# S5 token path rebuilt in channel-major layout with DRAM round trips, short-conv work moved off VectorE, PE kept in program order, prefetch depths retuned

A Trainium2 kernel in Tile, reviewed for correctness before it was run.

## The reference

~~~python
import jax
import jax.numpy as jnp
from jax import lax
import numpy as np
D_MODEL = 1024
BATCH = 1
SEQ = 1024
DEPTH = 1
SSM_WIDTH = D_MODEL // 2
SSM_GROUP = 16
SSM_GROUPS = SSM_WIDTH // SSM_GROUP
SSM_STATE = 64
DT_MIN = 1e-3
DT_MAX = 1e-1
CONV_CH = D_MODEL // 2
CONV_K = 3
HEAD_DIM = 64
N_HEADS = (D_MODEL // 2) // HEAD_DIM
N_KV_HEADS = 2
GQA = N_HEADS // N_KV_HEADS
ATTN_WIDTH = N_HEADS * HEAD_DIM
KV_WIDTH = N_KV_HEADS * HEAD_DIM
CMP_BLOCK = 32
SEL_BLOCK = 64
N_SELECT = 16
WINDOW = 512
CMP_HIDDEN = 256
Q_CHUNK = 64
FORCE_SCORE = 1e4
NSA_BRANCHES = 3
MIX_BRANCHES = 3
D_FF = -(-8 * D_MODEL // (3 * 256)) * 256
RMS_EPS = 1e-6
IN_WIDTH = SSM_WIDTH + 3 * CONV_CH + ATTN_WIDTH + 6 * KV_WIDTH + N_HEADS * NSA_BRANCHES + MIX_BRANCHES * D_MODEL
kernel_name = 'hybrid_s5_conv_nsa_gated_trunk'
def rms_norm(x, g):
    xf = x.astype(jnp.float32)
    y = xf * lax.rsqrt(jnp.mean(xf * xf, axis=-1, keepdims=True) + RMS_EPS)
    return (y * g.astype(jnp.float32)).astype(x.dtype)
def masked_softmax(s, mask):
    s = jnp.where(mask, s, -jnp.inf)
    m = jnp.max(s, axis=-1, keepdims=True)
    m = jnp.where(jnp.isfinite(m), m, 0.0)
    e = jnp.exp(s - m)
    return e / jnp.maximum(jnp.sum(e, axis=-1, keepdims=True), 1e-30)
def split_projection(z):
    sizes = ([SSM_WIDTH, CONV_CH, CONV_CH, CONV_CH, ATTN_WIDTH] + [KV_WIDTH] * 6
             + [N_HEADS * NSA_BRANCHES, MIX_BRANCHES * D_MODEL])
    return jnp.split(z, np.cumsum(sizes)[:-1].tolist(), axis=-1)
def s5_mixer(u, lam_re, lam_im, b_re, b_im, c_re, c_im, d_skip, log_dt, w_glu):
    bsz, seq, _ = u.shape
    f32 = jnp.float32
    uf = u.astype(f32).reshape(bsz, seq, SSM_GROUPS, SSM_GROUP)
    lam = lax.complex(lam_re.astype(f32), lam_im.astype(f32))
    dt = jnp.exp(log_dt.astype(f32))[:, None]
    lam_bar = jnp.exp(lam * dt)
    b = lax.complex(b_re.astype(f32), b_im.astype(f32))
    b_bar = ((lam_bar - 1.0) / lam)[..., None] * b
    c = lax.complex(c_re.astype(f32), c_im.astype(f32))
    bu = jnp.einsum('bsgh,gph->bsgp', uf.astype(jnp.complex64), b_bar)
    a = jnp.broadcast_to(lam_bar, bu.shape)
    def combine(left, right):
        a_l, b_l = left
        a_r, b_r = right
        return a_r * a_l, a_r * b_l + b_r
    _, states = lax.associative_scan(combine, (a, bu), axis=1)
    y = jnp.einsum('bsgp,ghp->bsgh', states, c).real + d_skip.astype(f32).reshape(SSM_GROUPS, SSM_GROUP) * uf
    y = jax.nn.gelu(y.reshape(bsz, seq, SSM_WIDTH)).astype(u.dtype)
    y_lin, y_gate = jnp.split(y @ w_glu, 2, axis=-1)
    return y_lin * jax.nn.sigmoid(y_gate)
def short_conv_mixer(xin, gate_b, gate_c, conv_w, w_out):
    z = gate_c * xin
    z = lax.conv_general_dilated(z, conv_w[:, None, :], window_strides=(1,), padding=[(CONV_K - 1, 0)],
                                 dimension_numbers=('NWC', 'WIO', 'NWC'), feature_group_count=CONV_CH)
    return (gate_b * z) @ w_out
def nsa_mixer(q, k_cmp, v_cmp, k_sel, v_sel, k_win, v_win, gate_logits,
              q_norm_g, k_norm_g, cmp_pe, cmp_w1, cmp_w2, w_o):
    bsz, seq, _ = q.shape
    f32 = jnp.float32
    scale = HEAD_DIM ** -0.5
    pos = jnp.arange(seq)
    def heads(t, n):
        return t.reshape(bsz, seq, n, HEAD_DIM)
    q = rms_norm(heads(q, N_HEADS), q_norm_g).reshape(bsz, seq, N_KV_HEADS, GQA, HEAD_DIM)
    n_cmp = seq // CMP_BLOCK
    def compress(t, which):
        blocks = heads(t, N_KV_HEADS).reshape(bsz, n_cmp, CMP_BLOCK, N_KV_HEADS, HEAD_DIM) + cmp_pe[which][:, None, :]
        blocks = blocks.transpose(0, 1, 3, 2, 4).reshape(bsz, n_cmp, N_KV_HEADS, CMP_BLOCK * HEAD_DIM)
        return jax.nn.gelu(blocks @ cmp_w1[which]) @ cmp_w2[which]
    kc = rms_norm(compress(k_cmp, 0), k_norm_g[0])
    vc = compress(v_cmp, 1)
    s = jnp.einsum('bqhgd,bchd->bhgqc', q, kc).astype(f32) * scale
    cmp_end = (jnp.arange(n_cmp) + 1) * CMP_BLOCK - 1
    p_cmp = masked_softmax(s, cmp_end[None, :] <= pos[:, None])
    o_cmp = jnp.einsum('bhgqc,bchd->bqhgd', p_cmp.astype(vc.dtype), vc)
    n_blocks = seq // SEL_BLOCK
    n_top = min(N_SELECT, n_blocks)
    imp = jnp.sum(p_cmp, axis=2).reshape(bsz, N_KV_HEADS, seq, n_blocks, SEL_BLOCK // CMP_BLOCK).sum(-1)
    blk = jnp.arange(n_blocks)[None, :]
    cur = (pos // SEL_BLOCK)[:, None]
    forced = (blk == 0) | (blk == cur) | (blk == cur - 1)
    visible = blk * SEL_BLOCK <= pos[:, None]
    imp = jnp.where(forced, FORCE_SCORE, jnp.where(visible, imp, -jnp.inf))
    _, sel_idx = lax.top_k(imp, n_top)
    ks_blocks = rms_norm(heads(k_sel, N_KV_HEADS), k_norm_g[1]).reshape(
        bsz, n_blocks, SEL_BLOCK, N_KV_HEADS, HEAD_DIM).transpose(0, 3, 1, 2, 4)
    vs_blocks = heads(v_sel, N_KV_HEADS).reshape(
        bsz, n_blocks, SEL_BLOCK, N_KV_HEADS, HEAD_DIM).transpose(0, 3, 1, 2, 4)
    pad = ((0, 0), (WINDOW, 0), (0, 0), (0, 0))
    kw_pad = jnp.pad(rms_norm(heads(k_win, N_KV_HEADS), k_norm_g[2]), pad)
    vw_pad = jnp.pad(heads(v_win, N_KV_HEADS), pad)
    b_ix = jnp.arange(bsz)[:, None, None, None]
    h_ix = jnp.arange(N_KV_HEADS)[None, :, None, None]
    n_sel_keys = n_top * SEL_BLOCK
    def query_chunk(c):
        start = c * Q_CHUNK
        t = start + jnp.arange(Q_CHUNK)
        qc = lax.dynamic_slice_in_dim(q, start, Q_CHUNK, axis=1)
        idx = lax.dynamic_slice_in_dim(sel_idx, start, Q_CHUNK, axis=2)
        kg = ks_blocks[b_ix, h_ix, idx].reshape(bsz, N_KV_HEADS, Q_CHUNK, n_sel_keys, HEAD_DIM)
        vg = vs_blocks[b_ix, h_ix, idx].reshape(bsz, N_KV_HEADS, Q_CHUNK, n_sel_keys, HEAD_DIM)
        key_pos = (idx[..., None] * SEL_BLOCK + jnp.arange(SEL_BLOCK)).reshape(bsz, N_KV_HEADS, Q_CHUNK, n_sel_keys)
        s_sel = jnp.einsum('bqhgd,bhqkd->bhgqk', qc, kg).astype(f32) * scale
        p_sel = masked_softmax(s_sel, (key_pos <= t[:, None])[:, :, None])
        o_sel = jnp.einsum('bhgqk,bhqkd->bqhgd', p_sel.astype(vg.dtype), vg)
        kwc = lax.dynamic_slice_in_dim(kw_pad, start, Q_CHUNK + WINDOW, axis=1)
        vwc = lax.dynamic_slice_in_dim(vw_pad, start, Q_CHUNK + WINDOW, axis=1)
        wpos = (start - WINDOW + jnp.arange(Q_CHUNK + WINDOW))[None, :]
        wmask = (wpos <= t[:, None]) & (wpos > t[:, None] - WINDOW) & (wpos >= 0)
        s_win = jnp.einsum('bqhgd,bkhd->bhgqk', qc, kwc).astype(f32) * scale
        p_win = masked_softmax(s_win, wmask)
        o_win = jnp.einsum('bhgqk,bkhd->bqhgd', p_win.astype(vwc.dtype), vwc)
        return o_sel, o_win
    o_sel, o_win = lax.map(query_chunk, jnp.arange(seq // Q_CHUNK))
    def unchunk(o):
        return jnp.moveaxis(o, 0, 1).reshape(bsz, seq, N_KV_HEADS, GQA, HEAD_DIM)
    g = jax.nn.sigmoid(gate_logits.astype(f32)).reshape(bsz, seq, N_KV_HEADS, GQA, NSA_BRANCHES).astype(q.dtype)
    o = g[..., 0:1] * o_cmp + g[..., 1:2] * unchunk(o_sel) + g[..., 2:3] * unchunk(o_win)
    return o.reshape(bsz, seq, ATTN_WIDTH) @ w_o
def setup_inputs(seed: int = 0) -> dict:
    key = jax.random.key(seed)
    ks = jax.random.split(key, 24)
    f32 = jnp.float32
    nl, G, P, H = DEPTH, SSM_GROUPS, SSM_STATE, SSM_GROUP
    def nrm(k, shape, scale):
        return scale * jax.random.normal(k, shape, f32)
    return {
        'x': nrm(ks[0], (BATCH, SEQ, D_MODEL), 1.0),
        'mix_norm_g': 1.0 + nrm(ks[1], (nl, D_MODEL), 0.02),
        'w_in': nrm(ks[2], (nl, D_MODEL, IN_WIDTH), D_MODEL ** -0.5),
        'ssm_lam_re': -0.5 + nrm(ks[3], (nl, G, P), 0.01),
        'ssm_lam_im': jnp.pi * jnp.arange(P, dtype=f32) + nrm(ks[4], (nl, G, P), 0.01),
        'ssm_b_re': nrm(ks[5], (nl, G, P, H), (2 * H) ** -0.5),
        'ssm_b_im': nrm(ks[6], (nl, G, P, H), (2 * H) ** -0.5),
        'ssm_c_re': nrm(ks[7], (nl, G, H, P), 0.5 ** 0.5),
        'ssm_c_im': nrm(ks[8], (nl, G, H, P), 0.5 ** 0.5),
        'ssm_d': nrm(ks[9], (nl, SSM_WIDTH), 1.0),
        'ssm_log_dt': jax.random.uniform(ks[10], (nl, G), f32, float(np.log(DT_MIN)), float(np.log(DT_MAX))),
        'ssm_w_glu': nrm(ks[11], (nl, SSM_WIDTH, 2 * D_MODEL), SSM_WIDTH ** -0.5),
        'conv_w': nrm(ks[12], (nl, CONV_K, CONV_CH), CONV_K ** -0.5),
        'conv_w_out': nrm(ks[13], (nl, CONV_CH, D_MODEL), CONV_CH ** -0.5),
        'q_norm_g': 1.0 + nrm(ks[14], (nl, HEAD_DIM), 0.02),
        'k_norm_g': 1.0 + nrm(ks[15], (nl, NSA_BRANCHES, HEAD_DIM), 0.02),
        'cmp_pe': nrm(ks[16], (nl, 2, CMP_BLOCK, HEAD_DIM), 0.1),
        'cmp_w1': nrm(ks[17], (nl, 2, CMP_BLOCK * HEAD_DIM, CMP_HIDDEN), (CMP_BLOCK * HEAD_DIM) ** -0.5),
        'cmp_w2': nrm(ks[18], (nl, 2, CMP_HIDDEN, HEAD_DIM), CMP_HIDDEN ** -0.5),
        'nsa_w_o': nrm(ks[19], (nl, ATTN_WIDTH, D_MODEL), ATTN_WIDTH ** -0.5),
        'w_out': nrm(ks[20], (nl, D_MODEL, D_MODEL), D_MODEL ** -0.5),
        'ffn_norm_g': 1.0 + nrm(ks[21], (nl, D_MODEL), 0.02),
        'ffn_w_gate_up': nrm(ks[22], (nl, D_MODEL, 2 * D_FF), D_MODEL ** -0.5),
        'ffn_w_down': nrm(ks[23], (nl, D_FF, D_MODEL), D_FF ** -0.5),
    }
def reference(x, mix_norm_g, w_in, ssm_lam_re, ssm_lam_im, ssm_b_re, ssm_b_im, ssm_c_re, ssm_c_im,
              ssm_d, ssm_log_dt, ssm_w_glu, conv_w, conv_w_out, q_norm_g, k_norm_g, cmp_pe, cmp_w1,
              cmp_w2, nsa_w_o, w_out, ffn_norm_g, ffn_w_gate_up, ffn_w_down):
    bsz, seq, _ = x.shape
    for i in range(DEPTH):
        h = rms_norm(x, mix_norm_g[i])
        (u, c_b, c_c, c_x, q, k_c, v_c, k_s, v_s, k_w, v_w, nsa_gates, mix_gates) = split_projection(h @ w_in[i])
        y_ssm = s5_mixer(u, ssm_lam_re[i], ssm_lam_im[i], ssm_b_re[i], ssm_b_im[i], ssm_c_re[i], ssm_c_im[i],
                         ssm_d[i], ssm_log_dt[i], ssm_w_glu[i])
        y_conv = short_conv_mixer(c_x, c_b, c_c, conv_w[i], conv_w_out[i])
        y_attn = nsa_mixer(q, k_c, v_c, k_s, v_s, k_w, v_w, nsa_gates, q_norm_g[i], k_norm_g[i],
                           cmp_pe[i], cmp_w1[i], cmp_w2[i], nsa_w_o[i])
        gates = jax.nn.sigmoid(mix_gates.astype(jnp.float32)).astype(x.dtype).reshape(bsz, seq, MIX_BRANCHES, D_MODEL)
        mixed = gates[:, :, 0] * y_ssm + gates[:, :, 1] * y_conv + gates[:, :, 2] * y_attn
        x = x + mixed @ w_out[i]
        h = rms_norm(x, ffn_norm_g[i])
        f_gate, f_up = jnp.split(h @ ffn_w_gate_up[i], 2, axis=-1)
        x = x + (jax.nn.silu(f_gate) * f_up) @ ffn_w_down[i]
    return x
_drawn_inputs = setup_inputs
def setup_inputs(seed=0):
    import zlib
    import numpy as np
    out = dict(_drawn_inputs(seed))
    spreads = {}
    factors = {'mix_norm_g': 2.788,
     'ssm_lam_re': 200.0,
     'q_norm_g': 23.174,
     'k_norm_g': 23.972,
     'cmp_pe': 10.303,
     'ffn_norm_g': 11.93,
     'ssm_lam_im': 37.272,
     'ssm_b_re': 50.728,
     'ssm_b_im': 50.808,
     'ssm_c_re': 50.056,
     'ssm_c_im': 50.088,
     'ssm_log_dt': 38.408}
    for name, (base, spread) in spreads.items():
        noise = np.random.default_rng([zlib.crc32(name.encode()), seed]).standard_normal(out[name].shape)
        drawn = base * np.exp(spread * noise) if base else spread * noise
        out[name] = jnp.asarray(drawn.astype(out[name].dtype))
    for name, factor in factors.items():
        out[name] = (out[name] * factor).astype(out[name].dtype)
    return out
~~~

## The kernel before

This version passed the check below.

Parts that the change does not touch are left out, as marked.

~~~python
from contextlib import ExitStack
import concourse.bass as bass
import concourse.tile as tile
from concourse import mybir
from concourse._compat import with_exitstack
from concourse.masks import make_identity
F32 = mybir.dt.float32
F32R = mybir.dt.float32r
I32 = mybir.dt.int32
AF = mybir.ActivationFunctionType
OP = mybir.AluOpType
AX = mybir.AxisListType
P = 128
S = 1024
D = 1024
NT = S // P
KD = D // P
HALF = 512
EPS = 1e-6
BIG = 1e30
C_U, C_B, C_C, C_X, C_Q = 0, 512, 1024, 1536, 2048
C_KC, C_VC, C_KS, C_VS, C_KW, C_VW, C_NG, C_MG = 2560, 2688, 2816, 2944, 3072, 3200, 3328, 3352
D_FF = 2816
NF = D_FF // P
R_CW, R_LR, R_PE, R_LI, R_QG, R_KG, R_DT = 16, 28, 44, 76, 92, 93, 96
N_ROWS = 112
class Trunk:
    def __init__(self, ctx, tc, ins, out):
        self.ctx, self.tc, self.nc = ctx, tc, tc.nc
        self.i, self.out = ins, out
        self.pool = ctx.enter_context(tc.tile_pool(name="pages", bufs=1))
        self.psum = ctx.enter_context(tc.tile_pool(name="psum", bufs=1, space=bass.MemoryType.PSUM))
        self.dram = ctx.enter_context(tc.tile_pool(name="spill", bufs=1, space=bass.MemoryType.DRAM))
    N_PAGES = 44
    N_HALF = 14
    def page(self, name, dt=F32):
        return self.pool.tile([P, 1024], dt, tag="pg", name=name, bufs=self.N_PAGES)
    def half(self, name, dt=F32):
        return self.pool.tile([P, 512], dt, tag="hp", name=name, bufs=self.N_HALF)
    def const(self, name, shape, dt=F32):
        return self.pool.tile(shape, dt, tag=name, name=name, bufs=1)
    def acc(self, name="acc"):
        return self.psum.tile([P, 512], F32, tag="bank", name=name, bufs=4)
    def wide(self, name="wide"):
        return self.psum.tile([P, 1024], F32, tag="wide", name=name, bufs=2)
    def split(self, hi, lo, src):
        self.nc.scalar.activation(hi, src, AF.Copy)
        self.nc.vector.tensor_tensor(lo, src, hi.bitcast(F32), op=OP.subtract)
    def split_scaled(self, hi, lo, src, g):
        self.nc.scalar.activation(hi, src, AF.Identity, scale=g)
        self.nc.vector.scalar_tensor_tensor(lo, src, g, hi.bitcast(F32), op0=OP.mult, op1=OP.subtract)
# ... lines 52 to 56 left out
    AHEAD = 2
    LOOK = 1
# ... lines 59 to 65 left out
    def _split(self, n):
# ... lines 67 to 74 left out
        for m in range(n + 1, n + self.AHEAD + 1):
            self._fetch(m)
    def weights(self, key=None):
        n = self.at
        assert self.specs[n].key == key, (n, self.specs[n].key, key)
# ... lines 80 to 84 left out
        return r
    def cols(self, w, k0, nk, c0, nc_, key=None):
        def f(t):
            return [(t[:, :nk * nc_].rearrange("p (k c) -> p k c", k=nk),
                     w[k0 * P:(k0 + nk) * P, c0:c0 + nc_].rearrange("(k p) c -> p k c", p=P))]
        f.used, f.key = nk * nc_, key
        return f
    def prod(self, out, w, m, ks, start=True, stop=True):
        hi, lo = w
        mh, ml = m
        n = len(ks)
        for j, k in enumerate(ks):
# ... lines 97 to 101 left out
            yield
    def run(self, g):
        for _ in g:
            pass
    def fill(self, n):
        if self.filler is None:
            return
# ... lines 109 to 114 left out
    filler = None
    def drain(self):
        if self.filler is not None:
            self.run(self.filler)
# ... lines 119 to 198 left out
    def kv_rows(self):
# ... lines 200 to 205 left out
        W = [self.weights() for _ in range(5)]
        A, B = (W[0], W[2]), (W[1], W[3], W[4])
# ... lines 208 to 262 left out
    def q_rows(self):
        nc = self.nc
        W = [self.weights() for _ in range(4)]
        self.q, self.ssq = [], self.const("ssq", [P, NT, 8])
        for t in range(NT):
# ... lines 268 to 278 left out
            for _ in range(2):
                next(self.side, None)
    def block(self, w, m, ks, evac):
        wh = lambda k: w[0][:, k * P:(k + 1) * P]
        wl = lambda k: w[1][:, k * P:(k + 1) * P]
# ... lines 284 to 288 left out
    def cmp_rows(self, half):
# ... lines 290 to 294 left out
        for which in range(2):
            A = self.cA[which]
# ... lines 297 to 445 left out
    def scores(self, t, kv, pair, br):
# ... lines 447 to 481 left out
        yield True
    def scale(self, unit=None):
        while self.unscaled and (unit is None or any(x[0] == unit for x in self.unscaled)):
            _, p, r = self.unscaled.pop(0)
# ... lines 486 to 488 left out
    def small(self):
        return self.pool.tile([P, 8], F32, tag="small", name="small", bufs=6)
    def chunk(self, unit, c):
        nc = self.nc
        (t, kv, pair, br), ph, nb, b0 = unit
# ... lines 494 to 540 left out
    def attention(self):
        self.spill_o = [self.dram.tile([P, 1024], F32, tag=f"so{a}", name=f"so{a}") for a in range(4)]
# ... lines 543 to 548 left out
        DEEP = 2
        def ahead(n):
            if n < len(units) and units[n][0] not in seen:
                seen.add(units[n][0])
                pcs[units[n][0]] = self.cmp_scores(units[n][0])
            for m in range(n + 1):
                if m < len(units) and next(gens[m], None):
                    self.pace(4)
                    return
        for _ in range(2 * (DEEP - 1)):
            ahead(DEEP - 2)
        self.cmp_flip(first)
        self.fill(16)
        for n, u in enumerate(units):
            t, kv, pair, br = u
            self.t = t
            while u not in self.scored:
                ahead(n)
            unit = (u,) + self.scored.pop(u)
            self.scale(u)
            if (kv, pair, br) == (1, 1, 1) and t + 1 < NT:
                self.cmp_flip(pcs.pop(t + 1))
                self.pace(4)
            if (kv, pair, br) == (0, 0, 1) and t + 1 < NT:
                self.q_stack(t + 1)
            if (pair, br) == (0, 0):
                self.flush()
                self.o = self.acc()
            todo = 2
            for c in range(0, unit[2], 2):
                if todo:
                    ahead(n + DEEP)
                    todo -= 1
                self.chunk(unit, c)
                if c == 0 and (pair, br) == (0, 0):
                    self.cmp_out(kv)
            while todo:
# ... lines 586 to 588 left out
    FR = (1.2, 0.8, 0.6, 0.52, 0.46, 0.44, 0.43, 0.42)
    def gates(self):
        nc = self.nc
        self.spill_g = [[self.dram.tile([P, 1024], F32, tag=f"sg{b}_{d}", name=f"sg{b}_{d}") for d in range(KD)]
                        for b in range(3)]
        for b in range(3):
            for d in range(KD):
                w = self.weights("g")
                def evac(half, s, ps):
                    o = self.half("tg")
                    nc.scalar.activation(o, ps, AF.Tanh, scale=0.5)
                    nc.sync.dma_start(self.spill_g[b][d][:, s], o)
                yield from self.block(w, (self.hh, self.hl), range(KD), evac)
    def u_rows(self):
        nc = self.nc
        W = [self.weights() for _ in range(4)]
        self.UN = [self.page("UN") for _ in range(4)]
        self.tab = {}
        def ahead():
            yield from self.s5_phases()
            yield from self.s5_tables(0, self.tab)
        steps = ahead()
        spill = self.dram.tile([S, HALF], F32, tag="su", name="su")
        for t in range(NT):
            ps = self.acc()
            tok = slice(t * P, (t + 1) * P)
            yield from self.prod(ps, (lambda k: self.hh[k][:, tok], lambda k: self.hl[k][:, tok]),
                                 (lambda k: W[k // 2][0][:, (k % 2) * 512:(k % 2) * 512 + 512],
                                  lambda k: W[k // 2][1][:, (k % 2) * 512:(k % 2) * 512 + 512]), range(KD))
            u = self.half("u")
            nc.scalar.activation(u, ps, AF.Copy)
            nc.sync.dma_start(spill[tok], u)
            for _ in range(8):
                next(steps, None)
        chunk = spill.rearrange("(n j) c -> j n c", j=8)
        for q in range(4):
            for k in range(8):
                nc.sync.dma_start(self.UN[q][:, k * P:(k + 1) * P], chunk[7 - k][:, q * P:(q + 1) * P])
        self.run(steps)
    def conv_rows(self):
        nc = self.nc
        self.cv, self.gp, self.gn_at = [], {}, 0
        for c in range(4):
            if c == 3:
                self.gate_fetch(0)
                self.gate_fetch(1)
            cb, cy, cv = self.page("cb"), self.page("cy"), self.page("cv")
            z = self.page("z")
            def evac_c(half, s, ps):
                nc.scalar.activation(cb[:, s], ps, AF.Copy)
            def evac_x(half, s, ps):
                nc.vector.tensor_tensor(z[:, s], ps, cb[:, s], op=OP.mult)
                if half == 0:
                    return
                w = [self.par[:, R_CW + k * 4 + c:R_CW + k * 4 + c + 1] for k in range(3)]
                nc.vector.tensor_scalar(cy, z, w[2], None, op0=OP.mult)
                nc.vector.scalar_tensor_tensor(cy[:, 1:], z[:, :1023], w[1], cy[:, 1:], op0=OP.mult, op1=OP.add)
                nc.vector.scalar_tensor_tensor(cy[:, 2:], z[:, :1022], w[0], cy[:, 2:], op0=OP.mult, op1=OP.add)
            def evac_b(half, s, ps):
                nc.vector.tensor_tensor(cv[:, s], ps, cy[:, s], op=OP.mult)
            for evac in (evac_c, evac_x, evac_b):
                yield from self.block(self.weights(), (self.hh, self.hl), range(KD), evac)
            self.cv.append(self.halves(cv))
    def cmul(self, eng, o, a, b, t, conj=False):
        (orr, oi), (ar, ai), (br, bi) = o, a, b
        eng.tensor_tensor(t[0], ar, br, op=OP.mult)
        eng.tensor_tensor(t[1], ai, bi, op=OP.mult)
        eng.tensor_tensor(orr, t[0], t[1], op=OP.subtract)
        eng.tensor_tensor(t[0], ar, bi, op=OP.mult)
        eng.tensor_tensor(t[1], ai, br, op=OP.mult)
        eng.tensor_tensor(oi, t[0], t[1], op=OP.add)
    def unit(self, eng, z, t):
        eng.tensor_tensor(t[0], z[0], z[0], op=OP.mult)
        eng.tensor_tensor(t[1], z[1], z[1], op=OP.mult)
        eng.tensor_tensor(t[0], t[0], t[1], op=OP.add)
# ... lines 664 to 666 left out
    def s5_setup(self):
        nc, i = self.nc, self.i
        v = nc.vector
        N = 16
# ... lines 671 to 727 left out
        LP = self.LP
# ... lines 729 to 814 left out
    def s5_tables(self, q, out):
        nc = self.nc
        v = nc.vector
        A = slice(4 * q, 4 * q + 4)
# ... lines 819 to 826 left out
        def powers(out, base, nk, neg):
# ... lines 828 to 845 left out
            yield
        yield from powers(cr, self.Cc, 9, True)
        bp = self.page("bp").rearrange("p (c a k h) -> p c a k h", c=2, a=4, k=8)
        yield from powers([bp[:, 0], bp[:, 1]], self.Bb, 8, False)
        ep = self.page("ep").rearrange("p (c a n) -> p c a n", c=2, a=4)
        v.tensor_copy(ep[:, :, :, 0:32], self.e32[:, :, A])
        yield
        for n in (5, 6):
            yield from self.turn((ep[:, 0], ep[:, 1]), n, A, t)
        out[q] = bp, cr, bb, ep
    def s5_carry(self, cr):
        cp = self.page("cp").rearrange("p (a g c) -> p a g c", a=4, g=2)
        for c in range(2):
            for g in range(2):
                self.nc.sync.dma_start(cp[c * 64:(c + 1) * 64, :, g].rearrange("p a (d h) -> p a d h", h=16),
                                       cr[c][g * 64:g * 64 + 64, :, 1:9])
        return cp
    def s5_kernel(self, q, cr, bb):
        nc = self.nc
        M = self.page("M").rearrange("p (a g c) -> p a g c", a=4, g=2)
        ps = self.acc()
        for a in range(4):
            for c in range(2):
                nc.tensor.matmul(ps[:32, a * P:(a + 1) * P], bb[:, c, a].rearrange("p g h -> p (g h)"),
                                 cr[c][:, a, 0:8].rearrange("p d h -> p (d h)"), start=c == 0, stop=c == 1)
        kz = self.page("kz")[:32, :960].rearrange("p (a c) -> p a c", a=4)
        nc.gpsimd.memset(kz[:, :, 0:112], 0.0)
        nc.scalar.activation(kz[:, :, 112:240], ps[:32].rearrange("p (a c) -> p a c", a=4), AF.Copy)
        dd = self.half("dd")[:32, :64].rearrange("p (a h) -> p a h", a=4)
        nc.vector.tensor_tensor(dd, self.eye2[:, None, :].to_broadcast([32, 4, 16]),
                                self.dT[:, 4 * q:4 * q + 4, None].to_broadcast([32, 4, 16]), op=OP.mult)
        nc.vector.tensor_tensor(kz[:, :, 112:128], kz[:, :, 112:128], dd, op=OP.add)
        for k in range(8):
            for g in range(2):
                nc.sync.dma_start(M[k * 16:(k + 1) * 16, :, g], kz[g * 16:(g + 1) * 16, :, k * 16:k * 16 + P])
        self.fill(self.F5)
        return M
    def s5_inputs(self, q, bp):
        nc = self.nc
        B = self.page("Bm").rearrange("p (a g c s) -> p a g c s", a=4, g=2, c=2)
        ps = self.wide()
        for j in range(4):
            for c in range(2):
                nc.tensor.transpose(ps[:, (j * 2 + c) * P:(j * 2 + c + 1) * P],
                                    bp[:, c, j].rearrange("p k h -> p (k h)"), self.ident)
        for c in range(2):
            nc.scalar.activation(B[:, :, :, c], ps.rearrange("p (j c g s) -> p c j g s", j=4, c=2, g=2)[:, c], AF.Copy)
        self.fill(2 * self.F5)
        return B
    def s5_order(self, q):
        self.ug[q] = self.page("UG")
        self.nc.scalar.activation(self.ug[q].rearrange("p (g k h) -> p g k h", g=8, k=8),
                                  self.UN[q].rearrange("p (k g h) -> p g k h", k=8, g=8), AF.Copy)
    def s5_tokens(self, q):
        nc = self.nc
        U = self.page("UT").rearrange("p (g n) -> p g n", g=8)
        un = self.ug.pop(q)
        ps = self.wide()
        for g in range(8):
            nc.tensor.transpose(ps[:, g * P:(g + 1) * P], un[:, g * P:(g + 1) * P], self.ident)
        nc.scalar.activation(U.rearrange("p g n -> p (g n)"), ps, AF.Copy)
        self.fill(2 * self.F5)
        return U
    def s5_scan(self, q, U, B, ep):
        nc = self.nc
        v = nc.vector
        V = self.page("V5").rearrange("p (c a n) -> p c a n", c=2, a=4)
        ps = self.wide()
        for j in range(8):
            nc.tensor.matmul(ps[:, j * P:(j + 1) * P], B[:, j // 2, j % 2].rearrange("p c s -> p (c s)"), U[:, j],
                             start=True, stop=True)
        pv = ps.rearrange("p (a g n) -> p g a n", a=4, g=2)
        for g in range(2):
            for c in range(2):
                o = V[g * 64:(g + 1) * 64, c]
                if c:
                    nc.scalar.activation(o, pv[c * 64:(c + 1) * 64, g], AF.Copy)
                else:
                    nc.vector.tensor_copy(o, pv[c * 64:(c + 1) * 64, g])
        self.fill(2 * self.F5)
        f = lambda x: x.rearrange("p a n -> p (a n)")
        vr, vi, ec, es = f(V[:, 0]), f(V[:, 1]), f(ep[:, 0]), f(ep[:, 1])
        t = [self.half("m5") for _ in range(3)]
        a, b = self.half("a5"), self.half("b5")
        for o, z, x0, x1, op in ((b, t[2], vi, vr, OP.subtract), (a, t[0], vr, vi, OP.add)):
# ... lines 931 to 936 left out
            for j in range(4):
                s = slice(j * P, (j + 1) * P)
                v.tensor_tensor_scan(o[:, s], self.mag8[:, 4 * q + j:4 * q + j + 1].to_broadcast([P, P]), z[:, s], 0.0,
                                     op0=OP.mult, op1=OP.add)
                if j % 2:
                    self.beat()
        X = self.page("X5").rearrange("p (a g n) -> p a g n", a=4, g=2)
        nc.gpsimd.memset(X[:, :, :, 0:1], 0.0)
        w = lambda x: x.rearrange("p (a n) -> p a n", a=4)[:, :, 0:127]
        ec, es = ep[:, 0, :, 0:127], ep[:, 1, :, 0:127]
        for c, x0, x1, op in ((0, a, b, OP.subtract), (1, b, a, OP.add)):
            v.tensor_tensor(w(t[0]), w(x0), ec, op=OP.mult)
            self.beat()
            v.tensor_tensor(w(t[1]), w(x1), es, op=OP.mult)
            self.beat()
            for g in range(2):
                pr = slice(g * 64, g * 64 + 64)
                v.tensor_tensor(X[c * 64:(c + 1) * 64, :, g, 1:], w(t[0])[pr], w(t[1])[pr], op=op)
                self.beat()
        return X
    def s5_out(self, q, U, M, X, cp):
        nc = self.nc
        Y = self.page("YN").rearrange("p (t g h) -> p t g h", t=8, g=8)
        ps = self.wide()
        for half in range(2):
            b = ps[:, half * 512:half * 512 + 512]
            for j in range(4):
                nc.tensor.matmul(b[:, j * P:(j + 1) * P], U[:, half * 4 + j], M[:, half * 2 + j // 2, j % 2],
                                 start=j == 0, stop=False, skip_group_check=True)
            for j in range(4):
                a, g = half * 2 + j // 2, j % 2
                nc.tensor.matmul(b[:, j * P:(j + 1) * P], X[:, a, g], cp[:, a, g], start=False, stop=j == 3,
                                 skip_group_check=True)
            self.fill(self.F5)
        nc.scalar.activation(Y.rearrange("p t g h -> p g t h"), ps.rearrange("p (g t h) -> p g t h", g=8, t=8),
                             AF.Gelu_apprx_tanh)
        self.fill(self.F5)
        yT = self.page("yT")
        ps = self.wide()
        for t in range(8):
            nc.tensor.transpose(ps[:, t * P:(t + 1) * P], Y[:, t].rearrange("p g h -> p (g h)"), self.ident)
        nc.scalar.activation(yT.rearrange("p (n t) -> p t n", t=8), ps.rearrange("p (t n) -> p t n", t=8), AF.Copy)
        self.fill(self.F5)
        self.yT.append(self.halves(yT))
    F5, F5S = 8, 16
    F5B = 3
    def beat(self):
        self.fill(self.F5B)
    def s5(self):
        self.yT, self.ug = [], {}
        tab = self.tab
        for q in range(4):
            bp, cr, bb, ep = tab.pop(q)
            M = self.s5_kernel(q, cr, bb)
            if q == 0:
                self.s5_order(0)
            cp = self.s5_carry(cr)
            U = self.s5_tokens(q)
            B = self.s5_inputs(q, bp)
            if q < 3:
                self.s5_order(q + 1)
            self.F5B = 3 if q < 3 else 5
            X = self.s5_scan(q, U, B, ep)
            if q < 3:
                for _ in self.s5_tables(q + 1, tab):
                    self.beat()
            self.fill(self.F5S)
            self.s5_out(q, U, M, X, cp)
    def halves(self, x):
        hi = self.page("mhi", F32R)
        lo = self.page("mlo", F32R)
        self.split(hi, lo, x)
        return hi, lo
    def gate_fetch(self, n):
        if n == self.gn_at < 3 * KD:
            self.gn_at += 1
            self.gp[n] = t = self.page("gp")
            self.nc.sync.dma_start(t, self.spill_g[(n // KD + 1) % 3][n % KD])
    def gate_page(self, b, d):
        n = (b - 1) % 3 * KD + d
        for m in range(n, n + 3):
            self.gate_fetch(m)
        return self.gp.pop(n)
    def mix_plain(self, branch, src, first, beside=None):
        nc = self.nc
        m = list(zip(*src))
        if first:
            self.m = [self.page("m") for _ in range(KD)]
        for d in range(KD):
            if d % 2 == 0:
                w = self.weights()
            g = self.gate_page(branch, d)
            wd = lambda x: (lambda k: x[:, k * 256 + (d % 2) * P:k * 256 + (d % 2) * P + P])
            for half in range(2):
                s = slice(half * HALF, half * HALF + HALF)
                ps = self.acc()
                yield from self.prod(ps, (wd(w[0]), wd(w[1])),
                                     (lambda k: m[0][k][:, s], lambda k: m[1][k][:, s]), range(4))
                o = self.m[d] if first else g
                nc.vector.scalar_tensor_tensor(o[:, s], g[:, s], 1.0, ps, op0=OP.add, op1=OP.mult)
            if beside:
                beside(d)
            if not first:
                nc.vector.tensor_tensor(self.m[d], self.m[d], g, op=OP.add)
    def mix_ssm(self):
        nc = self.nc
        m = list(zip(*self.yT))
        self.left = []
        for d in range(KD):
            w = self.weights()
            g = self.gate_page(0, d)
            if 3 <= d < 7:
# ... lines 1049 to 1052 left out
            for z in (1, 0):
                wd = lambda x: (lambda k: x[:, z * 512 + k * P:z * 512 + k * P + P])
                for half in range(2):
                    s = slice(half * HALF, half * HALF + HALF)
                    ps = self.acc()
                    yield from self.prod(ps, (wd(w[0]), wd(w[1])),
                                         (lambda k: m[0][k][:, s], lambda k: m[1][k][:, s]), range(4))
                    if z:
                        nc.scalar.activation(tg[:, s], ps, AF.Tanh, scale=0.5)
                    else:
                        nc.vector.scalar_tensor_tensor(tg[:, s], tg[:, s], 1.0, ps, op0=OP.add, op1=OP.mult)
            nc.vector.scalar_tensor_tensor(tg, g, 1.0, tg, op0=OP.add, op1=OP.mult)
            nc.vector.scalar_tensor_tensor(tg, tg, 0.5, self.m[d], op0=OP.mult, op1=OP.add)
            self.left_sums(d, tg)
    OUT = (1, 2, 5, 6, 3, 7, 4)
    def left_sums(self, d, tg):
        v, i = self.nc.vector, d // 2
        p = self.page("L", F32R)
        self.split(p[:, :512], p[:, 512:], tg[:, :512])
        if d % 2 == 0:
            self.left.append({"tg": tg, 1: p})
            return
        r = self.left[i]
# ... lines 1076 to 1114 left out
    def out_rows(self):
# ... lines 1116 to 1118 left out
        self.spill_x = self.dram.tile([S, D], F32, tag="sx", name="sx")
        up = self.ffn_up()
        seq, parts = self.out_seq, {}
        def load(t):
            x2[t] = self.page("x2")
            nc.sync.dma_start(x2[t], self.i["x"][0, t * P:(t + 1) * P, :])
        def split(n):
            if n >= len(seq) or n in parts:
                return
# ... lines 1128 to 1152 left out
        INTO = {1: ((0, 0),), 2: ((0, 0),), 5: ((1, 1),), 6: ((0, 1),), 3: ((0, 1),), 7: ((1, 1),), 4: ((1, 0),)}
# ... lines 1154 to 1249 left out
    ORDER = (1, 5, 2, 6, 7, 4, 3)
    RIGHT = {1: "11", 2: "21", 3: "22", 4: "T4", 5: "T1", 6: "T2", 7: "T3"}
    def ffn_up(self):
# ... lines 1253 to 1255 left out
        self.spill_a = {p: self.dram.tile([D_FF // 2, HALF], F32, tag=f"sa{p}", name=f"sa{p}") for p in self.ORDER}
        N = 3
# ... lines 1258 to 1274 left out
        def operand(n):
            if n >= len(flat) or flat[n] in ops:
                return
            i, z, p = flat[n]
            g = i, z, int(i >= N or i > 0 and p not in (1, 2))
            if g[2] == 0 and p == 2 and i < N - 2:
                fetch(groups.index(g) + 4)
            elif p == 5:
                fetch(max(groups.index(g) + 2, 2 * N + z))
            lo, hi = raw[g]
            a11, a21, a12, a22 = lo[:, :, 0], lo[:, :, 1], hi[:, :, 0], hi[:, :, 1]
            cut = lambda x: x.rearrange("p (k c) -> p k c", k=4)
            if p in (1, 2, 4):
                src = {1: a11, 2: a12, 4: a22}[p]
            else:
                src = cut(self.half("S"))
                x, y, op = {5: (a21, a22, OP.add), 6: (sums.get((i, z, 5)), a11, OP.subtract),
                            7: (a11, a21, OP.subtract), 3: (a12, sums.get((i, z, 6)), OP.subtract)}[p]
# ... lines 1293 to 1295 left out
            t = self.page("A", F32R)
            self.split(cut(t[:, :512]), cut(t[:, 512:]), src)
            ops[flat[n]] = t
        def finish(i, z, c, src, half, row):
# ... lines 1300 to 1308 left out
        def left(i):
            a11, a12, a21, a22 = (st.pop(("sg", i, half, row)) for half in range(2) for row in range(2))
            e = nc.gpsimd
            for p, o, x, y, op in ((5, a22, a21, a22, OP.add), (7, a21, a11, a21, OP.subtract),
                                   (6, a11, a22, a11, OP.subtract), (3, a12, a12, a11, OP.subtract)):
                e.tensor_tensor(o, x, y, op=op)
                nc.sync.dma_start(self.spill_a[p][i * P:(i + 1) * P], o)
            for row in range(2):
                st.pop(("sgp", i, row))
        def place(i, z, half, row):
            if z:
                return self.half("c")
            k = ("sgp", i, row)
            if k not in st:
                st[k] = self.page("sg")
            return st[k][:, half * HALF:half * HALF + HALF]
        for n in range(4):
            fetch(n)
        yield
        for n in range(3):
            operand(n)
        yield
        for n, (i, z, p) in enumerate(flat):
            if n in (3, 6, 9, 12):
                yield
            if n == len(flat) - 5:
                self.down = self.ffn_down()
                next(self.down)
            for m in range(n, n + 4):
                operand(m)
            g = st.setdefault((i, z), {})
            if p == 1:
                g["X"], g["p1"] = self.acc(), self.half("p1")
            elif p == 5:
                w = self.wide()
                g["W"], g["Z"] = w[:, :512], w[:, 512:]
            elif p == 6:
                g["Y"] = self.acc()
            ps = g[{1: "X", 2: "X", 5: "W", 3: "W", 7: "Z", 4: "Z", 6: "Y"}[p]]
            A = ops[flat[n]]
            ops[flat[n]] = True
            B = self.B[self.RIGHT[p]]
            for k in range(4):
                s = slice(k * P, (k + 1) * P)
                s2 = slice(512 + k * P, 512 + (k + 1) * P)
                b = B[k]
                for j, (x, y) in enumerate(((A[:, s], b[:, :512]), (A[:, s], b[:, 512:]), (A[:, s2], b[:, :512]))):
                    nc.tensor.matmul(ps, x, y, start=p in (1, 5, 6, 7) and k + j == 0, stop=k == 3 and j == 2,
                                     skip_group_check=True)
            if p == 1:
                nc.scalar.activation(g["p1"], ps, AF.Copy)
            elif p == 2:
                finish(i, z, None if z else place(i, z, 0, 0), ps, 0, 0)
            elif p == 6:
                g["U2"] = self.half("U2")
# ... lines 1364 to 1374 left out
            elif p == 3:
                c = place(i, z, 1, 0)
                v.tensor_tensor(c, g["U2"], ps, op=OP.add)
                finish(i, z, c, c, 1, 0)
                st.pop((i, z))
                if z:
                    left(i)
    DOWN = (1, 5, 6, 3, 7, 2, 4)
    INTO = {1: (0, 0), 5: (1, 1), 6: (0, 1), 3: (0, 1), 7: (1, 1), 2: (0, 0), 4: (1, 0)}
    def ffn_down(self):
        nc = self.nc
        dn = self.i["ffn_w_down"][0]
        NI = NF // 2
# ... lines 1388 to 1406 left out
        def follow(p, i):
            if p in (1, 5, 6, 2):
# ... lines 1409 to 1412 left out
                nc.vector.tensor_tensor(o, a, b, op=OP.subtract)
        def split(n):
            if n < len(seq) and n not in parts:
                fetch(n)
# ... lines 1417 to 1425 left out
        yield
        first = [self.acc() for _ in range(4)]
        second = None
        x2, held = {}, {}
        for n, (p, i) in enumerate(seq):
            chain = p in (1, 6, 7, 4)
            if i == 0 and p in (5, 2):
                second = []
                for _ in range(2):
                    a = self.wide()
                    second += [a[:, :512], a[:, 512:]]
            if p in (6, 3) and i >= NI - 5 and i < NI - 1:
                h, t = int(p == 3), i - NI + 5
                x2[h, t] = x = self.page("x2")
                nc.sync.dma_start(x, self.spill_x[(h * 4 + t) * P:(h * 4 + t + 1) * P, :])
            if p in (7, 2) and i >= NI - 5 and i < NI - 1:
                h, c = self.INTO[p]
                t = i - NI + 5
                o = x2[h, t][:, c * 512:c * 512 + 512]
                nc.vector.tensor_tensor(o, o, held[p, t], op=OP.add)
            for m in range(n, n + 3):
                split(m)
            act, w = parts.pop(n)
            for t in range(4):
                ps = (first if chain else second)[t]
                for j, (x, y) in enumerate(((0, 0), (0, 1), (1, 0))):
                    nc.tensor.matmul(ps, act[:, x * 512 + t * P:x * 512 + (t + 1) * P], w[:, y * 512:y * 512 + 512],
                                     start=i == 0 and j == 0 and p in (1, 5, 2), stop=i == NI - 1 and j == 2,
                                     skip_group_check=True)
                if i < NI - 1:
                    continue
                h, c = self.INTO[p]
                if p in (1, 5):
                    if t % 2 == 0:
                        two = self.page("held")
                    held[{1: 2, 5: 7}[p], t] = o = two[:, t % 2 * 512:t % 2 * 512 + 512]
                    nc.scalar.activation(o, ps, AF.Copy)
                    continue
                cs = slice(c * 512, c * 512 + 512)
                o = x2[h, t][:, cs]
                nc.vector.tensor_tensor(o, o, ps, op=OP.add)
                if p in (3, 7, 2, 4):
                    nc.sync.dma_start(self.out[0, (h * 4 + t) * P:(h * 4 + t + 1) * P, cs], o)
    def weight_list(self):
        i = self.i
        w = i["w_in"][0]
        ks = [self.cols(w, 4 * a, 4, C_KS, 256) for a in range(2)]
        kw = [self.cols(w, 3 * b, min(3, KD - 3 * b), C_KW, 280) for b in range(3)]
        L = [ks[0], kw[0], ks[1], kw[1], kw[2]]
        L += [self.cols(w, 0, KD, C_KC, P), self.cols(w, 0, KD, C_VC, P)]
        L += [self.cols(w, 2 * a, 2, C_Q, 512) for a in range(4)]
        w1 = [self.cols(i["cmp_w1"][0, n // 4], 4 * (n % 4), 4, 0, 256, "w1") for n in range(8)]
        g = [self.cols(w, 0, KD, C_MG + n * P, P, "g") for n in range(24)]
        L += g[:2] + w1[:3] + g[2:3] + w1[3:7] + g[3:4] + w1[7:] + g[4:]
        L += [self.cols(w, 2 * a, 2, C_U, 512) for a in range(4)]
        for c in range(4):
            L += [self.cols(w, 0, KD, c0 + c * P, P) for c0 in (C_C, C_X, C_B)]
        for m in (i["conv_w_out"][0], i["nsa_w_o"][0]):
            L += [self.cols(m, 0, 4, d * 256, 256) for d in range(4)]
        gl = i["ssm_w_glu"][0]
        def glu(d):
            def f(t):
                v = t.rearrange("p (z k c) -> p z k c", z=2, k=4)
                return [(v[:, z], gl[:, z * D + d * P:z * D + d * P + P].rearrange("(k p) c -> p k c", p=P))
                        for z in range(2)]
            f.used, f.key = 1024, None
            return f
        L += [glu(d) for d in range(KD)]
        return L
@with_exitstack
def trunk_kernel(ctx, tc, ins, out):
# ... lines 1497 to 1499 left out
    k.constants()
    k.AHEAD, k.LOOK = 0, 0
    k.stream(k.weight_list())
    params = k.parameters()
    for n in range(2):
        k._fetch(n)
    xs.append(k.load_x(1))
    for n in range(2, 5):
        k._fetch(n)
    for t in range(2, 5):
        xs.append(k.load_x(t))
    next(params)
    for t in range(5, NT):
        xs.append(k.load_x(t))
    for n in range(5, 7):
        k._fetch(n)
    ss = k.const("ssx", [P, NT])
    k.hh = [k.page("hh", F32R) for _ in range(KD)]
    k.hl = [k.page("hl", F32R) for _ in range(KD)]
    def norm(t):
        k.square_sum(xs[t], ss[:, t:t + 1])
# ... lines 1521 to 1529 left out
    for t in k.kv_rows():
        if t + 1 < NT:
            k.h_block(t + 1, xn)
        if t + 2 < NT:
            xn = norm(t + 2)
        if t == 4:
            k.run(params)
        if t == 6:
            for n in range(5, 7):
                k._split(n)
            for n in range(7, 11):
                k._fetch(n)
    k.AHEAD, k.LOOK = 2, 1
    k.masks()
    k.run(k.cmp_rows(0))
    for n in range(7, 11):
        k._split(n)
    k.run(k.cmp_rows(1))
    k.run(k.q_rows())
    k.filler = k.gates()
    k.k_stacks(0)
    k.k_stacks(1)
    k.run(k.side)
    k.QS = {}
    k.gate_values()
    k.q_stack(0)
    for n in k.compress():
        k.fill(n or 1)
    k.attention()
    k.drain()
    k.run(k.u_rows())
    def tail():
        yield from k.conv_rows()
        raw, o = [], []
        for a in range(4):
            raw.append(k.page("oraw"))
            nc.sync.dma_start(raw[a], k.spill_o[a])
        def split(d):
            if d >= 4:
                o.append(k.halves(raw[d - 4]))
        yield from k.mix_plain(1, k.cv, True, split)
        yield from k.mix_plain(2, o, False)
    k.filler = tail()
    k.fill(24)
    k.s5()
    k.drain()
    k.run(k.mix_ssm())
    k.out_rows()
    k.run(k.down)
_INS = ['x', 'mix_norm_g', 'w_in', 'ssm_lam_re', 'ssm_lam_im', 'ssm_b_re', 'ssm_b_im', 'ssm_c_re', 'ssm_c_im',
        'ssm_d', 'ssm_log_dt', 'ssm_w_glu', 'conv_w', 'conv_w_out', 'q_norm_g', 'k_norm_g', 'cmp_pe', 'cmp_w1',
        'cmp_w2', 'nsa_w_o', 'w_out', 'ffn_norm_g', 'ffn_w_gate_up', 'ffn_w_down']
def kernel(**inputs):
    import numpy as np
    import concourse.bacc as bacc
    from concourse.bass_utils import run_bass_kernel_spmd
    nc = bacc.Bacc("TRN2", target_bir_lowering=False, num_devices=1, dynamic_dma_scratch_size=4096)
    arrays, args = {}, {}
    for name in _INS:
        a = np.ascontiguousarray(inputs[name])
        arrays[f"in_{name}_dram"] = a
        args[name] = nc.dram_tensor(f"in_{name}_dram", a.shape, mybir.dt.from_np(a.dtype), kind="ExternalInput").ap()
    out = nc.dram_tensor("out_0_dram", (1, S, D), F32, kind="ExternalOutput").ap()
    with tile.TileContext(nc) as tc:
        trunk_kernel(tc, args, out)
    r = run_bass_kernel_spmd(nc, [arrays], core_ids=[0])
    return r.results[0]["out_0_dram"]
~~~

## The change

The S5 input projection is now computed channel-major, one 128-channel block at a time. Each block is written to DRAM and read back already in the (position, channel) by chunk layout the scan needs, so the ScalarE reorder and the PE transposes disappear. The S5 output product swaps its operands so its result can be regrouped through DRAM in the same way. Convolution elementwise work moves to ScalarE and GpSimd, the fourth input block joins the filler stream, and PE follows program order while S5 and the filler are interleaved.

~~~diff
--- before.py
+++ after.py
@@ -598,58 +598,63 @@
                     o = self.half("tg")
                     nc.scalar.activation(o, ps, AF.Tanh, scale=0.5)
                     nc.sync.dma_start(self.spill_g[b][d][:, s], o)
                 yield from self.block(w, (self.hh, self.hl), range(KD), evac)
-    def u_rows(self):
-        nc = self.nc
-        W = [self.weights() for _ in range(4)]
-        self.UN = [self.page("UN") for _ in range(4)]
-        self.tab = {}
+    def u_block(self, q, beside=None):
+        nc = self.nc
+        ut = self.page("ut").rearrange("p (j n) -> p j n", j=8)
+        def evac(half, s, ps):
+            nc.scalar.activation(ut[:, :, half * 64:half * 64 + 64], ps.rearrange("p (n j) -> p j n", j=8), AF.Copy)
+            if beside:
+                beside()
+        yield from self.block(self.weights(), (self.hh, self.hl), range(KD), evac)
+        spill = self.dram.tile([P, 8, P], F32, tag=f"su{q}", name=f"su{q}")
+        nc.sync.dma_start(spill, ut)
+        self.U[q] = U = self.page("UT").rearrange("p (g n) -> p g n", g=8)
+        back = spill.rearrange("(g h) j n -> j h g n", g=8)
+        for k in range(8):
+            nc.sync.dma_start(U[k * 16:(k + 1) * 16], back[7 - k])
+    def u_blocks(self):
+        self.tab, self.U = {}, {}
         def ahead():
             yield from self.s5_phases()
             yield from self.s5_tables(0, self.tab)
         steps = ahead()
-        spill = self.dram.tile([S, HALF], F32, tag="su", name="su")
-        for t in range(NT):
-            ps = self.acc()
-            tok = slice(t * P, (t + 1) * P)
-            yield from self.prod(ps, (lambda k: self.hh[k][:, tok], lambda k: self.hl[k][:, tok]),
-                                 (lambda k: W[k // 2][0][:, (k % 2) * 512:(k % 2) * 512 + 512],
-                                  lambda k: W[k // 2][1][:, (k % 2) * 512:(k % 2) * 512 + 512]), range(KD))
-            u = self.half("u")
-            nc.scalar.activation(u, ps, AF.Copy)
-            nc.sync.dma_start(spill[tok], u)
-            for _ in range(8):
+        def beside():
+            for _ in range(11):
                 next(steps, None)
-        chunk = spill.rearrange("(n j) c -> j n c", j=8)
-        for q in range(4):
-            for k in range(8):
-                nc.sync.dma_start(self.UN[q][:, k * P:(k + 1) * P], chunk[7 - k][:, q * P:(q + 1) * P])
+        for q in range(3):
+            yield from self.u_block(q, beside)
         self.run(steps)
     def conv_rows(self):
         nc = self.nc
-        self.cv, self.gp, self.gn_at = [], {}, 0
+        self.cv, self.gp, self.gn_at, last = [], {}, 0, None
         for c in range(4):
             if c == 3:
-                self.gate_fetch(0)
-                self.gate_fetch(1)
+                self.LOOK = 1
             cb, cy, cv = self.page("cb"), self.page("cy"), self.page("cv")
             z = self.page("z")
             def evac_c(half, s, ps):
                 nc.scalar.activation(cb[:, s], ps, AF.Copy)
             def evac_x(half, s, ps):
-                nc.vector.tensor_tensor(z[:, s], ps, cb[:, s], op=OP.mult)
+                nc.scalar.activation(z[:, s], ps, AF.Copy)
                 if half == 0:
                     return
                 w = [self.par[:, R_CW + k * 4 + c:R_CW + k * 4 + c + 1] for k in range(3)]
-                nc.vector.tensor_scalar(cy, z, w[2], None, op0=OP.mult)
+                nc.gpsimd.tensor_tensor(z, z, cb, op=OP.mult)
+                nc.scalar.activation(cy, z, AF.Copy, scale=w[2])
                 nc.vector.scalar_tensor_tensor(cy[:, 1:], z[:, :1023], w[1], cy[:, 1:], op0=OP.mult, op1=OP.add)
                 nc.vector.scalar_tensor_tensor(cy[:, 2:], z[:, :1022], w[0], cy[:, 2:], op0=OP.mult, op1=OP.add)
             def evac_b(half, s, ps):
-                nc.vector.tensor_tensor(cv[:, s], ps, cy[:, s], op=OP.mult)
+                nc.scalar.activation(cv[:, s], ps, AF.Copy)
+                if half:
+                    nc.gpsimd.tensor_tensor(cv, cv, cy, op=OP.mult)
             for evac in (evac_c, evac_x, evac_b):
                 yield from self.block(self.weights(), (self.hh, self.hl), range(KD), evac)
-            self.cv.append(self.halves(cv))
+                if evac is evac_c and last is not None:
+                    self.cv.append(self.halves(last))
+            last = cv
+        self.cv.append(self.halves(last))
     def cmul(self, eng, o, a, b, t, conj=False):
         (orr, oi), (ar, ai), (br, bi) = o, a, b
         eng.tensor_tensor(t[0], ar, br, op=OP.mult)
         eng.tensor_tensor(t[1], ai, bi, op=OP.mult)
@@ -891,22 +896,8 @@
         for c in range(2):
             nc.scalar.activation(B[:, :, :, c], ps.rearrange("p (j c g s) -> p c j g s", j=4, c=2, g=2)[:, c], AF.Copy)
         self.fill(2 * self.F5)
         return B
-    def s5_order(self, q):
-        self.ug[q] = self.page("UG")
-        self.nc.scalar.activation(self.ug[q].rearrange("p (g k h) -> p g k h", g=8, k=8),
-                                  self.UN[q].rearrange("p (k g h) -> p g k h", k=8, g=8), AF.Copy)
-    def s5_tokens(self, q):
-        nc = self.nc
-        U = self.page("UT").rearrange("p (g n) -> p g n", g=8)
-        un = self.ug.pop(q)
-        ps = self.wide()
-        for g in range(8):
-            nc.tensor.transpose(ps[:, g * P:(g + 1) * P], un[:, g * P:(g + 1) * P], self.ident)
-        nc.scalar.activation(U.rearrange("p g n -> p (g n)"), ps, AF.Copy)
-        self.fill(2 * self.F5)
-        return U
     def s5_scan(self, q, U, B, ep):
         nc = self.nc
         v = nc.vector
         V = self.page("V5").rearrange("p (c a n) -> p c a n", c=2, a=4)
@@ -955,54 +946,60 @@
                 self.beat()
         return X
     def s5_out(self, q, U, M, X, cp):
         nc = self.nc
-        Y = self.page("YN").rearrange("p (t g h) -> p t g h", t=8, g=8)
+        Y = self.page("YN")
         ps = self.wide()
         for half in range(2):
             b = ps[:, half * 512:half * 512 + 512]
             for j in range(4):
-                nc.tensor.matmul(b[:, j * P:(j + 1) * P], U[:, half * 4 + j], M[:, half * 2 + j // 2, j % 2],
+                nc.tensor.matmul(b[:, j * P:(j + 1) * P], M[:, half * 2 + j // 2, j % 2], U[:, half * 4 + j],
                                  start=j == 0, stop=False, skip_group_check=True)
             for j in range(4):
                 a, g = half * 2 + j // 2, j % 2
-                nc.tensor.matmul(b[:, j * P:(j + 1) * P], X[:, a, g], cp[:, a, g], start=False, stop=j == 3,
+                nc.tensor.matmul(b[:, j * P:(j + 1) * P], cp[:, a, g], X[:, a, g], start=False, stop=j == 3,
                                  skip_group_check=True)
             self.fill(self.F5)
-        nc.scalar.activation(Y.rearrange("p t g h -> p g t h"), ps.rearrange("p (g t h) -> p g t h", g=8, t=8),
-                             AF.Gelu_apprx_tanh)
-        self.fill(self.F5)
-        yT = self.page("yT")
-        ps = self.wide()
-        for t in range(8):
-            nc.tensor.transpose(ps[:, t * P:(t + 1) * P], Y[:, t].rearrange("p g h -> p (g h)"), self.ident)
-        nc.scalar.activation(yT.rearrange("p (n t) -> p t n", t=8), ps.rearrange("p (t n) -> p t n", t=8), AF.Copy)
-        self.fill(self.F5)
-        self.yT.append(self.halves(yT))
+        nc.scalar.activation(Y, ps, AF.Gelu_apprx_tanh)
+        spill = self.dram.tile([P, 8, P], F32, tag=f"sy{q}", name=f"sy{q}")
+        nc.sync.dma_start(spill, Y.rearrange("p (g n) -> p g n", g=8))
+        yT = self.page("yT").rearrange("p (t n) -> p t n", t=8)
+        back = spill.rearrange("(t h) g n -> g h t n", t=8)
+        for g in range(8):
+            nc.sync.dma_start(yT[g * 16:(g + 1) * 16], back[g])
+        self.fill(2 * self.F5)
+        self.last = yT
+    def s5_parts(self):
+        hi, lo = self.page("mhi", F32R), self.page("mlo", F32R)
+        cut = lambda x: x.rearrange("p (n t) -> p n t", t=8)
+        self.split(cut(hi), cut(lo), self.last.rearrange("p t n -> p n t"))
+        self.yT.append((hi, lo))
     F5, F5S = 8, 16
-    F5B = 3
+    F5B, due = 3.5, 0.0
     def beat(self):
-        self.fill(self.F5B)
+        self.due += self.F5B
+        self.fill(int(self.due))
+        self.due -= int(self.due)
     def s5(self):
-        self.yT, self.ug = [], {}
+        self.yT = []
         tab = self.tab
         for q in range(4):
             bp, cr, bb, ep = tab.pop(q)
             M = self.s5_kernel(q, cr, bb)
-            if q == 0:
-                self.s5_order(0)
             cp = self.s5_carry(cr)
-            U = self.s5_tokens(q)
+            U = self.U[q]
             B = self.s5_inputs(q, bp)
-            if q < 3:
-                self.s5_order(q + 1)
-            self.F5B = 3 if q < 3 else 5
+            if q:
+                self.s5_parts()
+            self.F5B = 3.5 if q < 3 else 5
             X = self.s5_scan(q, U, B, ep)
             if q < 3:
                 for _ in self.s5_tables(q + 1, tab):
                     self.beat()
             self.fill(self.F5S)
             self.s5_out(q, U, M, X, cp)
+        self.fill(32)
+        self.s5_parts()
     def halves(self, x):
         hi = self.page("mhi", F32R)
         lo = self.page("mlo", F32R)
         self.split(hi, lo, x)
@@ -1020,13 +1017,15 @@
     def mix_plain(self, branch, src, first, beside=None):
         nc = self.nc
         m = list(zip(*src))
         if first:
-            self.m = [self.page("m") for _ in range(KD)]
+            self.m = []
         for d in range(KD):
             if d % 2 == 0:
                 w = self.weights()
             g = self.gate_page(branch, d)
+            if first:
+                self.m.append(self.page("m"))
             wd = lambda x: (lambda k: x[:, k * 256 + (d % 2) * P:k * 256 + (d % 2) * P + P])
             for half in range(2):
                 s = slice(half * HALF, half * HALF + HALF)
                 ps = self.acc()
@@ -1324,13 +1323,13 @@
             return st[k][:, half * HALF:half * HALF + HALF]
         for n in range(4):
             fetch(n)
         yield
-        for n in range(3):
+        for n in range(5):
             operand(n)
         yield
         for n, (i, z, p) in enumerate(flat):
-            if n in (3, 6, 9, 12):
+            if n in (5, 7, 9, 12):
                 yield
             if n == len(flat) - 5:
                 self.down = self.ffn_down()
                 next(self.down)
@@ -1476,11 +1475,13 @@
         L += [self.cols(w, 2 * a, 2, C_Q, 512) for a in range(4)]
         w1 = [self.cols(i["cmp_w1"][0, n // 4], 4 * (n % 4), 4, 0, 256, "w1") for n in range(8)]
         g = [self.cols(w, 0, KD, C_MG + n * P, P, "g") for n in range(24)]
         L += g[:2] + w1[:3] + g[2:3] + w1[3:7] + g[3:4] + w1[7:] + g[4:]
-        L += [self.cols(w, 2 * a, 2, C_U, 512) for a in range(4)]
+        u = [self.cols(w, 0, KD, C_U + q * P, P) for q in range(4)]
+        L += u[:3]
         for c in range(4):
             L += [self.cols(w, 0, KD, c0 + c * P, P) for c0 in (C_C, C_X, C_B)]
+        L += u[3:]
         for m in (i["conv_w_out"][0], i["nsa_w_o"][0]):
             L += [self.cols(m, 0, 4, d * 256, 256) for d in range(4)]
         gl = i["ssm_w_glu"][0]
         def glu(d):
@@ -1556,24 +1557,28 @@
     for n in k.compress():
         k.fill(n or 1)
     k.attention()
     k.drain()
-    k.run(k.u_rows())
+    k.run(k.u_blocks())
     def tail():
         yield from k.conv_rows()
+        k.gate_fetch(0)
+        yield from k.u_block(3)
         raw, o = [], []
-        for a in range(4):
-            raw.append(k.page("oraw"))
-            nc.sync.dma_start(raw[a], k.spill_o[a])
         def split(d):
+            if 1 <= d < 5:
+                raw.append(k.page("oraw"))
+                nc.sync.dma_start(raw[-1], k.spill_o[d - 1])
             if d >= 4:
                 o.append(k.halves(raw[d - 4]))
         yield from k.mix_plain(1, k.cv, True, split)
         yield from k.mix_plain(2, o, False)
+    k.LOOK = 2
     k.filler = tail()
-    k.fill(24)
-    k.s5()
-    k.drain()
+    with tc.manual_schedule(engines={mybir.EngineType.PE}):
+        k.fill(24)
+        k.s5()
+        k.drain()
     k.run(k.mix_ssm())
     k.out_rows()
     k.run(k.down)
 _INS = ['x', 'mix_norm_g', 'w_in', 'ssm_lam_re', 'ssm_lam_im', 'ssm_b_re', 'ssm_b_im', 'ssm_c_re', 'ssm_c_im',
~~~

## The check

The check is the build for the chip, then a run in the instruction-level simulator with its race detector on. The run must end, and the outputs must be finite and agree with the reference within bounds. The ways it can end:

A. it passes
B. a data race: two accesses to the same memory (SBUF, PSUM or DRAM) that nothing orders, a PSUM bank conflict among them
C. a semaphore race: a wait that different increments can meet, or an increment or clear that is not ordered with a wait and can change what the wait sees
D. deadlock or hang: instructions wait on each other for ever, whether the build finds the cycle, the simulator stops, or the run times out
E. NaN or inf turns up in an output or on the way
F. wrong values: finite, but they differ from the reference by more than the check allows
G. a read of memory that was never written or still holds another tile's data, or an access out of bounds
H. the build refuses the kernel: no space, an operand or instruction that the hardware rules do not allow, or a check of the builder such as low-precision accumulation
I. the chip stops the program with an error

## The review, before the run

**Input layout.** Before, `UN` held chunk `7-k`, and the transposes gave partition `k*16+h`, column `(g, n)`. Now `ut[c, j, n]` holds token `n*8+j`: `ps.rearrange("p (n j) -> p j n", j=8)` puts 64 chunks of each half at `half*64`. `back[7 - k]` gives `spill[g*16+h, 7-k, n]`, shape [16, 8, 128], into `U[k*16:(k+1)*16]`. This is the same map. Two evacuations fill `ut`, and eight DMAs fill all 128 partitions of `U`.

**Output layout.** With `M` and `cp` stationary, the result is `[(t h), n]` per group. `back[g]` reads `[h, t, n]` into `yT[g*16:(g+1)*16]`. `s5_parts` then writes `hi[p, n*8+t]`, the old token order. Start flags are unchanged: `j == 0` clears the bank, and the other groups use disjoint columns. This matches the `has_written` rule on the Trainium skill's page "PSUM — Partial Sum Buffer".

**DRAM ordering.** `su{q}` and `sy{q}` are separate tiles, each written by one DMA and then read by eight. Tile orders these as it ordered the old `su` spill.

**Convolution.** `z` is copied for both halves and multiplied by `cb` once, in SBUF, so GpSimd never touches PSUM. The taps keep their shifts. `self.halves(last)` runs after the next `evac_c` and once after the loop, which makes four `cv` entries. `AF.Copy` with `scale=w[2]` as a [P,1] operand should be legal, although visible code uses `Identity` for that case.

**Weight order.** `u[:3]`, twelve conv blocks, `u[3:]`, then the two output matrices is exactly the order of the `weights()` calls. All have key None.

**`self.U[3]`.** The fourth q reads it while the code is being built, so the filler must already have passed `u_block(3)`. If `prod` yields three times per k (its body is hidden), conv is 576 steps and the block 48, so about 625 `next` calls are needed. The fills before that point are 24 + 3·(8+16+16+63+16+32) + 8 = 485, plus 10.5 per yield of `s5_tables`. The 63 assumes 18 beats in the scan. About 14 table yields suffice. The old pacing, tuned to use up a 960-step filler, suggests 20 to 30.

**Other lists.** `s5_parts` runs for q = 1, 2, 3 and once after the loop, giving four `yT` pairs. Raw pages arrive at d = 1..4 and are split at d = 4..7. `gate_fetch(0)` leaves `gn_at` at 1, which `gate_page` accepts.

**Page slots (44).** With PE in order, a later PE read can no longer run early to free a page, so this matters most.
- During q1's scan, `LOOK = 2`: hh/hl 16, U 2, weights 8, cv pairs 4, conv temporaries 4, yT 2, S5 5, which is 41.
- Around `u_block(3)`, with `LOOK` back to 1: 16 + 1 + 6 + 8 + 1 gate + 4 + 5 + `ut`, which is 42.
- At q3's `s5_parts`, late in the first mix: cv 8, weights 6, gates 3, m 7, o 6, raw 1, yT 6, last 1, U 1, S5 4, which is 43.

The old version comes to about 43 by the same count. Deferred raw loads and the single early gate fetch save pages later, when `LOOK` is back to 1.

**PSUM slots.** The filler opens one `acc` at a time and S5 one more, against four. `wide` is used only by S5, one tile after another.

**`ffn_up`.** `operand` is still called in the same sequence, so each fetch precedes its use. The yield count is unchanged. Products 3, 4 and 6 run earlier. From the grouping expression the first twelve products appear to be p = 1 or 2, whose right operands `11` and `21` both come from the first token half. Two more A pages and an early fetch raise pressure in `out_rows`.

**Numerics.** The three-term split products are the same with sides exchanged, and everything else is fp32.

**Least trust.** Page supply under `tc.manual_schedule(engines={mybir.EngineType.PE})`, with one or two slots spare, and in `out_rows` after the earlier operands.

A 75%, B 3%, C 1%, D 10%, E 1%, F 3%, G 2%, H 5%, I 0%.
Forecast: A.

## The result

The version passed the check. It also gave the right result on a Trainium2 chip.

## Why

The two outcomes shown are a pass in the simulator with its race detector on, and a right result on a trn2 chip. No run with a part of the change left out is shown, so the account of why it holds comes from the code.

**Input regrouping.** The removed path put `chunk[7 - k]` in column block `k` and transposed it, which left partition `k*16+h` and column `(g, n)`. The new path writes `ut[c, j, n]`, token `n*8+j`, through `ps.rearrange("p (n j) -> p j n", j=8)`. It then reads `back[7 - k]` into `U[k*16:(k+1)*16]`. Both give the same element. Writing `back[k]` would reverse the positions inside each 8-token chunk and give finite, wrong values (not run).

**Output regrouping.** With `M` and `cp` as the first operand, the result is `[(t h), n]` per group instead of `[n, (t h)]`. `back[g]` gives `[h, t, n]`, and `s5_parts` restores token order through `cut`, column `n*8+t`. The accumulation pattern is kept. `start=j == 0` marks only the first product in the bank, the other three take disjoint columns, and the `cp` products add on top. The Trainium skill, "PSUM — Partial Sum Buffer", says such a start clears the written-bits of the whole bank. A start on a later group in the first loop would therefore clear the bits of the groups before it, and their `cp` products would overwrite instead of adding; a start in the second loop would drop earlier sums as well (not run).

**DRAM round trips.** Each `su{q}` and `sy{q}` is its own tile with one writing DMA and eight reading DMAs, all through tile handles, so the framework adds the waits. The write of `ut` stands after `yield from self.block(...)`, so both halves are evacuated before it.

**In-place products.** `evac_x` returns at `if half == 0`, and `evac_b` multiplies only under `if half:`. Each product over a full page therefore runs once, after both copies. Without the guard the product at the first half would read the second half of the page before it is copied (not run). GpSimd works on SBUF pages only, since ScalarE copies out of PSUM first.

**Weight order.** `u[:3]`, the twelve convolution blocks and `u[3:]` match the order of the `weights()` calls. The key is None for all of these, so the assert in `weights` could not tell a swapped block of the same shape.

**Build-time order.** `U = self.U[q]` is a plain dictionary read. It works for q = 3 only because the fills have already driven the generator past `k.u_block(3)`. With too few fills it would be a Python KeyError. The pass shows that the count sufficed, not by how much. `s5_parts` runs for q = 1, 2, 3 and once at the end, each time on the previous `self.last`, so four pairs arrive in channel order.

**Page slots.** The `pg` tag has 44 slots. The deeper look-ahead ends with setting `self.LOOK = 1` at c = 3, and fetching `raw` pages at d = 1 to 4 and one gate page early instead of two saves pages after that. Appending `m` pages one by one does not lower the count, since a tile takes its slot at its first write. The build finished, so no slot cycle exists under the program order set for PE.

**Not settled.** The peak number of live pages is not shown. The bodies of `fill`, `prod` and `out_rows` are partly left out, so the slack in the filler count and the effect of `range(5)` in `ffn_up` rest on the pass alone. What `manual_schedule` does exactly is not documented in the material above.

## On a chip

The simulator pass alone is no proof that each DRAM read-back sees landed data on a chip. The Trainium skill, "DMA: Bandwidth & Descriptors", says only the full completion count orders a DMA behind one whose bytes it reads. The reported chip run gave the right result, which answers this for that run; nothing shown gives its speed.

## The review in hindsight

The forecast A was right. What decided it was tracing both regroupings to the same element map ("This is the same map") and counting the build-time order of `self.U[3]` and the page slots. It did not stop at the remark that the framework orders DRAM tiles.

The count for `self.U[3]` took three yields per k and 18 beats in the scan. Both depend on lines left out, and the review marked both as assumptions. The page totals of 41, 42 and 43 are estimates of the same kind. The pass agrees with them but does not confirm the numbers, and the 10% left on D was a fair price for that.

The review also took `manual_schedule` to mean plain PE program order, as the description of the change says, without a printed definition of the call. That was the cautious reading, and nothing in the outcome contradicts it.

## What to carry to other kernels

When transposes are replaced by strided round trips through memory, write the old and the new element map as index formulas and compare them, reversals included. When a generator is interleaved by counted steps, check that everything read from it at build time has been produced by then. When the order of consumers changes, compare the list that feeds them call by call, above all where a key cannot tell the items apart. In a matmul with swapped operands, check again which product carries the start flag in each bank.
